# A change to a kernel

A Trainium2 kernel in raw Bass. Each change is traced through the code before it is run; then its result is given, and at the end why.

## The inputs

From the reference program:

~~~python
D_MODEL = 1024
BATCH = 1
SEQ = 512
DEPTH = 1
DEC_BATCH = 8
DEC_SEQ = 1
PAST_LEN = 1024
PAGE_SIZE = 128
LRU_WIDTH = D_MODEL
LRU_BLOCKS = 16
LRU_BLOCK = LRU_WIDTH // LRU_BLOCKS
CONV_W = 4
LRU_C = 8.0
N_HEADS = 16
N_KV = 4
GROUP = N_HEADS // N_KV
HEAD_DIM = 64
WINDOW = 128
NEG_INF = -1e30
N_GROUPS = 4
EXPERTS_PER_GROUP = 8
N_EXPERTS = N_GROUPS * EXPERTS_PER_GROUP
TOP_K = 2
EXPERT_FF = D_MODEL // 2
MOE_BLOCK = 128
ALPHA = (2 * DEPTH) ** 0.25
BETA = (8 * DEPTH) ** -0.25
LN_EPS = 1e-5
SPLITS = (LRU_WIDTH, LRU_WIDTH, N_HEADS * HEAD_DIM, N_KV * HEAD_DIM, N_KV * HEAD_DIM, D_MODEL, D_MODEL)
IN_WIDTH = sum(SPLITS)
kernel_name = "hawk_swa_sink_hiermoe_deepnorm_step"
~~~

The reference program's inputs, by name, type and shape:

~~~text
x_prompt: float32 [1, 512, 1024]
x_sample: float32 [8, 1, 1024]
cache_k: float32 [8, 128, 4, 64]
cache_v: float32 [8, 128, 4, 64]
state_conv: float32 [8, 3, 1024]
state_lru_h: float32 [8, 1024]
w_in: float32 [1024, 5632]
b_in: float32 [5632]
w_conv: float32 [4, 1024]
b_conv: float32 [1024]
w_rg: float32 [16, 64, 64]
b_rg: float32 [16, 64]
w_ig: float32 [16, 64, 64]
b_ig: float32 [16, 64]
lru_lambda: float32 [1024]
sinks: float32 [16]
w_lru_out: float32 [1024, 1024]
w_attn_out: float32 [1024, 1024]
w_o: float32 [1024, 1024]
ln1_g: float32 [1024]
ln1_b: float32 [1024]
w_group: float32 [1024, 4]
b_group: float32 [4]
w_router: float32 [1024, 32]
b_router: float32 [32]
w_gate: float32 [32, 1024, 512]
w_up: float32 [32, 1024, 512]
w_down: float32 [32, 512, 1024]
ln2_g: float32 [1024]
ln2_b: float32 [1024]
~~~

## The kernel

This version passes the check below. Parts that the changes do not touch are left out, as marked.

~~~python
from contextlib import ExitStack
import concourse.bass as bass
from concourse import mybir
F32 = mybir.dt.float32
F32R = mybir.dt.float32r
BF16 = mybir.dt.bfloat16
U32 = mybir.dt.uint32
I32 = mybir.dt.int32
ALU = mybir.AluOpType
ACT = mybir.ActivationFunctionType
AX = mybir.AxisListType
P = 128
D = 1024
KT = D // P
SEQ = 512
NS = 8
T = SEQ + NS
HT = T // 2
TT = 5
ROWS = [P, P, P, P, NS]
CONV = 4
NQ, NKV, GRP, HD, WIN = 16, 4, 4, 64, 128
NB = SEQ // WIN
NG, EPG = 4, 8
NE = NG * EPG
FF = D // 2
ALPHA = 2.0 ** 0.25
EPS = 1e-5
BIG = 1e30
# ... lines 30 to 32 left out
FARAWAY = 8192
# ... lines 34 to 39 left out
SLOT = 16384
# ... lines 41 to 51 left out
R_WCONV, R_BCONV, R_BRG, R_BIG, R_LAM, NVEC = 44, 76, 84, 92, 100, 108
# ... lines 53 to 76 left out
_place(23, ("ss",))
_place(24, ("sn",))
_place(25, ("st",))
# ... lines 80 to 85 stand in the diff
    STEPS.append(("tile", _t))
    STEPS += AFTER.get(_t, [])
def build(nc, A, O):
    ctx = ExitStack()
    with ctx:
        base = 16512
        def at(name, shape, dt, off):
# ... lines 93 to 111 left out
        vec = at("vec", [NVEC, P], F32, oC + 4096 * 5)
        st = at("st", [32, D], F32, oC + 4096 * 6)
# ... lines 114 to 147 left out
        cf = at("cf", [P, 8], F32, oJ + 2432)
        ncf = at("ncf", [P, 8], F32, oJ + 2464)
        lam = at("lam", [P, 4, 8], F32, oJ + 2496)
# ... lines 151 to 168 left out
        rb = at("rb", [P, NG + NE], F32, oJ + 3072 + 1152)
        st6 = at("st6", [P, 2, 2, 6], F32, oJ + 4480)
        mv = at("mv", [P, 3, 4], F32, oJ + 4608)
        ro = [oH]
        def rt(name, shape, dt=F32):
            n = 1
            for s in shape[1:]:
                n *= s
            t = at(name, shape, dt, ro[0])
            ro[0] += (n * (2 if dt == BF16 else 4) + 31) // 32 * 32
            return t
        lgG, lgE = rt("lgG", [P, TT, NG]), rt("lgE", [P, TT, NE])
        io4 = rt("io4", [P, NG])
        io32 = rt("io32", [P, NE])
        io128 = rt("io128", [P, P])
        io48 = rt("io48", [P, NBLK])
        tri = rt("tri", [P, P])
        triB = rt("triB", [P, P], BF16)
        oneB = rt("oneB", [P, P], BF16)
        valid = rt("valid", [P, TT])
        tokv = rt("tokv", [P, 2, TT])
        off = rt("off", [P, 1])
# ... lines 191 to 197 stand in the diff
        cum = rt("cum", [P, 4, NE])
        ov16 = rt("ov16", [P, NOV, NE])
        assert ro[0] <= oI
# ... lines 201 to 217 left out
        f0 = [at(f"f0{n}", [P, D], F32, 4096 * n) for n in range(TT)]
        f1 = [at(f"f1{n}", [P, D], F32, 4096 * (TT + n)) for n in range(TT)]
        z2 = [at(f"z2{n}", [P, D], F32, 3 * SLOT + 4096 * n) for n in range(3)]
        y_out = [at(f"yout{n}", [P, D], F32, 3 * SLOT + 12288 + 4096 * n) for n in range(2)]
        xr2 = [at(f"xr2{n}", [P, D], F32, 6 * SLOT + 4096 * n) for n in range(TT)]
        ln2G = at("ln2G", [P, D], F32, oI)
        ln2B = at("ln2B", [P, D], F32, oI + 4096)
        pair = [ctx.enter_context(nc.psum_tensor(f"ps{n}", [P, 2, 512], F32)) for n in range(4)]
        flat = [p[:, :, :].rearrange("p a b -> p (a b)") for p in pair]
        bank = [pair[n // 2][:, n % 2, :] for n in range(8)]
# ... lines 228 to 231 left out
        s_vec, s_st, s_wg, s_snk, s_snr = sem("vec_loaded"), sem("state_loaded"), sem("gate_w_loaded"), sem("sinks_loaded"), sem("row_sinks_loaded")
        s_x = [sem(f"token_tile_loaded{n}") for n in range(TT)]
# ... lines 234 to 239 left out
        s_cf = sem("decay_ready")
        s_lamE = sem("lambda_exp")
# ... lines 242 to 270 left out
        s_mix, s_z, s_sd = sem("sum_ready"), sem("ln_stats"), sem("ln_root")
        s_x1 = sem("x1_ready")
        s_x1o = [sem(f"x1_stored{n}") for n in range(2)]
        s_x1T, s_x1c, s_lg, s_lgc = sem("x1_T"), sem("x1_T_copied"), sem("logits"), sem("logits_kept")
        s_rd, s_re = sem("route_differences"), sem("route_exps")
        s_hot, s_pre, s_oh10, s_tab, s_tabc, s_tabo = sem("one_hots"), sem("ranks"), sem("slot_one_hots"), sem("tables"), sem("tables_kept"), sem("overflow_table")
        s_rcst, s_turn = sem("router_constants"), sem("pool_turn")
# ... lines 278 to 288 left out
        s_nr, s_nz, s_y2, s_y3 = sem("ln2_factors"), sem("ln2_normal"), sem("ln2_scaled"), sem("y_ready")
        s_yo = [sem(f"y_stored{n}") for n in range(2)]
        d_c, p_c = sem("dve_order"), sem("pool_order")
# ... lines 292 to 313 left out
        def _(sp):
            sp.dma_start(xrow[0][:, :], A["x_prompt"][0, 0:P, :]).then_inc(s_x[0], 16)
# ... lines 316 to 320 left out
            def half_chunk(hc):
# ... lines 322 to 325 left out
                if kind == "q":
                    p2, m = i // 4, (i % 4) // 2
                    for a in range(2):
                        for h in range(2):
                            sp.dma_start(dst[:, :, h * P + a * HD:h * P + (a + 1) * HD],
                                         w_q[:, :, p2, a, m * P + h * HD:m * P + (h + 1) * HD]).then_inc(s, 16)
# ... lines 332 to 338 left out
                    c = W_IN_COL.get(kind, 0) + i * P
                    sp.dma_start(dst[:, :, :], w[:, :, c:c + 256]).then_inc(s, 16)
            for n in range(1, 4):
# ... lines 342 to 347 stand in the diff
                blocks = src.rearrange("(k a) i j -> a i k j", a=2)
                for a in range(2):
                    sp.dma_start(dst[a * HD:(a + 1) * HD, :, a * HD:(a + 1) * HD], blocks[a, :, :, :]).then_inc(s_wg, 16)
            sp.dma_start(sk8[:, :], A["sinks"].rearrange("(a n) -> a n", a=1).to_broadcast([P, NQ])).then_inc(s_snk, 16)
# ... lines 352 to 371 left out
            for dst, src in ((lnG, A["ln1_g"]), (lnB, A["ln1_b"])):
                sp.dma_start(dst[:, :], src.rearrange("(a n) -> a n", a=1).to_broadcast([P, D])).then_inc(s_ln, 16)
            sp.wait_ge(s_rec, 8)
            sp.dma_start(wr[:, :, 0:NG], A["w_group"].rearrange("(k p) n -> p k n", p=P)).then_inc(s_ln, 16)
            sp.dma_start(wr[:, :, NG:], A["w_router"].rearrange("(k p) n -> p k n", p=P)).then_inc(s_ln, 16)
# ... lines 377 to 418 left out
            for dst, src in ((ln2G, A["ln2_g"]), (ln2B, A["ln2_b"])):
                sp.dma_start(dst[:, :], src.rearrange("(a n) -> a n", a=1).to_broadcast([P, D])).then_inc(s_l2, 16)
            sp.wait_ge(s_gup, NE - 2)
            for n in ORDER:
                sp.dma_start(xr2[n][0:ROWS[n], :], rows(x1_rows, n)).then_inc(s_xr, 16)
            sp.wait_ge(s_tabo, 1)
            n_over = sp.value_load(ovT[0:1, NOV:NOV + 1], min_val=0, max_val=NOV)
            with sp.If(n_over > 0):
                with sp.Fori(0, NOV) as i:
# ... lines 428 to 433 left out
                    sp.dma_start(slot[2][:, :, :].rearrange("p a b -> p (a b)"),
                                 A["w_down"][bass.ds(ex, 1), :, :].rearrange("e (p j) d -> p (e j d)", p=P)).then_inc(s_ov["w"], 16)
                sp.wait_ge(s_ov["free"], NOV + 1)
            for j in range(3):
                sp.wait_ge(s_sct[j], 16 * len(range(j, NE, 3)))
            for n in ORDER:
                sp.dma_start(f0[n][0:ROWS[n], :], rows(ff_rows[0], n)).then_inc(s_x[n], 16)
                sp.dma_start(f1[n][0:ROWS[n], :], rows(ff_rows[1], n)).then_inc(s_x[n], 16)
            for m, n in enumerate(ORDER):
                sp.wait_ge(s_y3, m + 1)
                dst = O["y_prompt"][0, n * P:(n + 1) * P, :] if n < 4 else O["y_sample"][:, 0, :]
                sp.dma_start(dst, y_out[m % 2][0:ROWS[n], :]).then_inc(s_yo[m % 2], 16)
            sp.wait_ge(s_yo[0], 48)
            sp.wait_ge(s_yo[1], 32)
            sp.wait_ge(s_x1o[0], 48)
# ... lines 449 to 454 left out
        def _(pool):
            gp = nc.gpsimd
            pc = [0]
            def link(ins):
                pc[0] += 1
                ins.then_inc(p_c, 1)
                pool.wait_ge(p_c, pc[0])
            def turn():
                pool.sem_inc(s_turn, 1)
            gp.memset(wrg[:, :, :], 0.0).then_inc(s_cst, 1)
            gp.memset(wig[:, :, :], 0.0).then_inc(s_cst, 1)
            link(gp.memset(ident[:, :], 0.0))
            gp.affine_select(out=ident[:, :], in_=ident[:, :], compare_op=ALU.not_equal, fill=1.0, base=0,
                             pattern=[[-1, P]], channel_multiplier=1).then_inc(s_cst, 1)
            gp.memset(xp[:, :, 0:3], 0.0).then_inc(s_cst, 1)
            gp.memset(epsT[:, :], EPS).then_inc(s_cst, 1)
# ... lines 471 to 473 left out
            gp.affine_select(out=mask[:, :], in_=mask[:, :], compare_op=ALU.is_ge, fill=-BIG * 8, base=WIN,
                             pattern=[[-1, 256]], channel_multiplier=1).then_inc(s_cst, 1)
# ... lines 476 to 485 left out
            pool.dma_start(O["k_win_sample"][:, 0:WIN - 1, :, :].rearrange("b w k d -> b (w k d)"),
                           A["cache_k"][:, 1:WIN, :, :].rearrange("b w k d -> b (w k d)")).then_inc(s_copy, 16)
            pool.dma_start(O["v_win_sample"][:, 0:WIN - 1, :, :].rearrange("b w k d -> b (w k d)"),
                           A["cache_v"][:, 1:WIN, :, :].rearrange("b w k d -> b (w k d)")).then_inc(s_copy, 16)
# ... lines 490 to 497 left out
            pool.dma_start(cK[:, :, :], A["cache_k"].rearrange("b w k d -> w b (k d)")).then_inc(s_ck, 16)
            pool.dma_start(cV[1:P, :, :], A["cache_v"][:, 1:WIN, :, :].rearrange("b w k d -> w b (k d)")).then_inc(s_cv_ld, 16)
# ... lines 500 to 505 left out
            gp.memset(qz[:, :, :], 0.0).then_inc(s_qz, 1)
            pool.wait_ge(s_ohv, 2)
            pool.dma_start(O["h_prompt"], oh[0:1, :]).then_inc(s_oh_out, 16)
            pool.dma_start(O["h_sample"], oh[1:NS + 1, :]).then_inc(s_oh_out, 16)
            pool.wait_ge(s_proj, NT)
            gp.memset(lgG[:, :, :], 0.0).then_inc(s_rcst, 1)
            gp.memset(lgE[:, :, :], 0.0).then_inc(s_rcst, 1)
            gp.iota(io4[:, :], [[1, NG]], base=0, channel_multiplier=0, allow_small_or_imprecise_dtypes=True).then_inc(s_rcst, 1)
            gp.iota(io32[:, :], [[1, NE]], base=0, channel_multiplier=0, allow_small_or_imprecise_dtypes=True).then_inc(s_rcst, 1)
# ... lines 515 to 521 stand in the diff
                                  pattern=[[1, P]], channel_multiplier=-1))
# ... lines 523 to 535 stand in the diff
            for j in range(BODY):
                link(gp.memset(xg[j][:, :], 0.0))
            pool.wait_ge(s_tabc, 3)
            def fetch(dst, index, signal):
                pool.indirect_dma_start(out=dst[:, :], out_offset=None, in_=x1_half,
                                        in_offset=bass.IndirectOffsetOnAxis(ap=index[:, 0:1], axis=0),
                                        bounds_check=2 * T - 1, oob_is_err=False).then_inc(signal, 16)
            def store(src, index, signal):
                pool.indirect_dma_start(out=ff_half, out_offset=bass.IndirectOffsetOnAxis(ap=index[:, 0:1], axis=0),
                                        in_=src[:, :], in_offset=None,
                                        bounds_check=4 * T - 1, oob_is_err=False).then_inc(signal, 16)
            def gather(i, c, first=False):
# ... lines 548 to 550 left out
                gp.tensor_copy(idG[j][:, :], tabG[:, bass.ds(e, 1)]).then_inc(s_ig, 1)
# ... lines 552 to 554 left out
            def scatter(i, c):
# ... lines 556 to 558 left out
                gp.tensor_copy(idD[j][:, :], tabD[:, bass.ds(e, 1)]).then_inc(s_id, 1)
# ... lines 560 to 577 left out
            with pool.If(n_over > 0):
# ... lines 579 to 581 left out
                with pool.Fori(0, NOV) as i:
                    pool.wait_ge(s_ov["free"], i + 1)
                    gp.tensor_copy(idG[0][:, :], tabG[:, bass.ds(i + NE, 1)]).then_inc(s_ov["ix"], 1)
                    gp.tensor_copy(idD[0][:, :], tabD[:, bass.ds(i + NE, 1)]).then_inc(s_ov["ix"], 1)
# ... lines 586 to 588 left out
                    pool.wait_ge(s_ov["ye"], i + 1)
                    turn()
# ... lines 591 to 597 stand in the diff
                if m == 1:
                    pool.wait_ge(s_y3, 1)
                if m >= 2:
                    pool.wait_ge(s_yo[m % 2], 16 * (m // 2))
                gp.tensor_tensor(y_out[m % 2][0:r, :], z2[m % 3][0:r, :], ln2B[0:r, :], ALU.add).then_inc(s_y3, 1)
        @block.tensor
        def _(pe):
# ... lines 605 to 614 left out
            for n in range(TT):
                r = ROWS[n]
                pe.wait_ge(s_x[n], 16)
# ... lines 618 to 757 left out
            def vectors_t():
                pe.wait_ge(s_vec, 16 * 11)
                nc.tensor.transpose(bank[4][:, 0:NVEC], vec[:, :], ident[0:NVEC, 0:NVEC]).then_inc(s_vT, 1)
                pe.wait_ge(s_st, 32)
# ... lines 762 to 773 stand in the diff
                    kv()
                elif what == "oc":
# ... lines 776 to 782 left out
                elif what == "pv":
                    attend(*args)
                elif what == "sk":
                    cache_t(*args)
                elif what == "ss":
                    sample_scores()
                elif what == "st":
# ... lines 790 to 804 stand in the diff
                        pe.wait_ge(s_lo, NT + k + 1)
                    lo = woL[k // 4][:, k % 4, :]
                    for p, (x, w) in enumerate(((mgH, woH[:, k, :]), (mgH, lo), (mgL, woH[:, k, :]))):
# ... lines 808 to 815 stand in the diff
                    pe.wait_ge(s_x1c, m)
# ... lines 817 to 822 stand in the diff
                for k in range(KT):
                    last = mm(bank[6 + k2][0:r, 0:NG + NE], x1T[k2][:, k, 0:r], wr[:, k, :], start=(k == 0), stop=(k == KT - 1))
# ... lines 825 to 838 stand in the diff
                    mm(bank[7][:, n * NE:(n + 1) * NE], oneB[:, :], hotB[:, m, :], start=False, stop=(m == n - 1))
            for m in range(TT):
                last = mm(bank[7][:, TT * NE:(TT + 1) * NE], oneB[:, :], hotB[:, m, :], start=(m == 0), stop=(m == TT - 1))
# ... lines 842 to 913 left out
            with pe.If(n_over > 0):
                with pe.Fori(0, NOV) as i:
# ... lines 916 to 922 left out
                    transpose_gu(gu[0], s_ov["gt"])
                    pe.wait_ge(s_ov["h"], i + 1)
# ... lines 925 to 934 stand in the diff
                        last = mm(pair[m % 2][0:r, h, :], ident[0:r, 0:r], f[n][0:r, h * 512:(h + 1) * 512], start=(k == 0), stop=(k == 1))
                last.then_inc(s_mix, 1)
# ... lines 937 to 956 stand in the diff
                sc.activation(xTh[:, :, n * P:n * P + r], flat[n % 2].rearrange("p (k c) -> p k c", k=KT)[:, :, 0:r],
                              ACT.Copy).then_inc(s_xh, 1)
# ... lines 959 to 963 left out
            def read_tile(t):
# ... lines 965 to 971 left out
                if kind == "lx":
# ... lines 973 to 977 left out
                    sc.activation(xp[:, i, 3 + SEQ + 3:XPW:CONV], ps[:, 1, SEQ - HT:HT], ACT.Identity, bias=bias).then_inc(s_eva, 1)
# ... lines 979 to 1085 left out
            for step in STEPS:
                what, args = step[0], step[1:]
# ... lines 1088 to 1115 left out
            def root_of(m, before):
                r = ROWS[ORDER[m]]
                act.wait_ge(s_z, before + m + 1)
                sc.activation(mv[0:r, m % 3, 2:3], mv[0:r, m % 3, 1:2], ACT.Sqrt, bias=epsT[0:r, :]).then_inc(s_sd, 1)
            def x1_t(m):
                r = ROWS[ORDER[m]]
                act.wait_ge(s_x1T, m + 1)
                if m >= 2:
# ... lines 1124 to 1138 stand in the diff
                if c >= 3:
                    act.wait_ge(s_gt, e - 2)
                sc.activation(gu[j][:, :], bank[1 + j], ACT.Copy).then_inc(s_gue, 1)
# ... lines 1142 to 1178 left out
            def normalise(m):
                r = ROWS[ORDER[m]]
                act.wait_ge(s_nr, m + 1)
                sc.activation(z2[m % 3][0:r, :], z2[m % 3][0:r, :], ACT.Identity, scale=mv[0:r, m % 3, 3:4],
# ... lines 1183 to 1189 stand in the diff
        def _(dve):
            v = nc.vector
            dc = [0]
            def mark(ins):
                dc[0] += 1
                ins.then_inc(d_c, 1)
                return dc[0]
            def link(ins):
                dve.wait_ge(d_c, mark(ins))
            def split_x(n):
                r = ROWS[n]
                dve.wait_ge(s_xh, n + 1)
                v.tensor_tensor(xTl[:, :, n * P:n * P + r], flat[n % 2].rearrange("p (k c) -> p k c", k=KT)[:, :, 0:r],
                                xTh[:, :, n * P:n * P + r].bitcast(F32), ALU.subtract).then_inc(s_xl, 1)
            def w_lo(t):
                dve.wait_ge(s_hi, t + 1)
                v.tensor_tensor(wcol(t, rawL), wcol(t, raw), whi(t).bitcast(F32), ALU.subtract).then_inc(s_lo, 1)
# ... lines 1207 to 1211 left out
            v.tensor_copy(col[:, :], bank[4][:, 0:NVEC]).then_inc(s_col, 1)
# ... lines 1213 to 1215 left out
            la = col[:, R_LAM:R_LAM + 8]
            link(v.tensor_scalar(lam[:, 2, :], la, -1.0, None, ALU.mult))
            v.tensor_tensor(lam[:, 0, :], lam[:, 2, :], la, ALU.max).then_inc(s_lam, 1)
            dve.wait_ge(s_stT, 1)
            stp = bank[5][:, 0:256].rearrange("p (k r) -> p k r", k=KT)
            for j in range(3):
# ... lines 1222 to 1242 stand in the diff
                                       in1=woH[:, k, :].bitcast(F32), op0=ALU.mult, op1=ALU.subtract).then_inc(s_lo, 1)
            def conv(i):
                dve.wait_ge(*emptied(i))
# ... lines 1246 to 1395 left out
            def read_tile(t):
                kind, i = TILES[t]
                if kind == "ly":
# ... lines 1399 to 1408 left out
                    v.tensor_tensor(recL[:, i, 0:T], yb[:, :], recH[:, i, 0:T].bitcast(F32), ALU.subtract).then_inc(s_rec, 1)
# ... lines 1410 to 1416 left out
                elif kind == "ao":
# ... lines 1418 to 1424 left out
                    v.tensor_tensor(mgL[:, i, 0:T], sg[:, i % 4, :], mgH[:, i, :].bitcast(F32), ALU.subtract).then_inc(s_mg, 1)
            for t in range(2, AHEAD):
                w_lo(t)
            for step in STEPS:
                what, args = step[0], step[1:]
                if what == "tile":
                    t = args[0]
                    if t + AHEAD < NT:
                        w_lo(t + AHEAD)
# ... lines 1434 to 1439 stand in the diff
                    gated(*args)
                elif what == "sq":
                    square(*args)
# ... lines 1443 to 1470 left out
            def norm_stats(z, r, k):
                v.bn_stats(st6[0:r, k % 2, 0, :], z[0:r, 0:512]).then_inc(d_c, 1)
                dc[0] += 1
                link(v.bn_stats(st6[0:r, k % 2, 1, :], z[0:r, 512:D]))
                v.bn_aggr(mv[0:r, k, 0:2], st6[0:r, k % 2, :, :]).then_inc(s_z, 1)
            def stats1(m):
                n = ORDER[m]
                r = ROWS[n]
                z, k = z1[m % 2], m % 3
                dve.wait_ge(s_mix, m + 1)
                dve.wait_ge(s_x[n], 32)
                if m == 0:
                    dve.wait_ge(s_proj, NT)
                link(v.scalar_tensor_tensor(out=z[0:r, :], in0=xre[m % 2][0:r, :], scalar=ALPHA, in1=flat[m % 2][0:r, :],
                                            op0=ALU.mult, op1=ALU.add))
                norm_stats(z, r, k)
            def scale1(m):
                r, z, k = ROWS[ORDER[m]], z1[m % 2], m % 3
                dve.wait_ge(s_ln, 96)
                dve.wait_ge(s_z, m + 1)
                link(v.scalar_tensor_tensor(out=z[0:r, :], in0=z[0:r, :], scalar=mv[0:r, k, 0:1], in1=lnG[0:r, :],
                                            op0=ALU.subtract, op1=ALU.mult))
                dve.wait_ge(s_sd, m + 1)
                link(v.reciprocal(mv[0:r, k, 3:4], mv[0:r, k, 2:3]))
                if m >= 2:
                    dve.wait_ge(s_x1o[m % 2], 16 * (m // 2))
                    dve.wait_ge(s_x1T, m - 1)
# ... lines 1498 to 1576 stand in the diff
            link(v.tensor_tensor(f[5], f[5], f[0], ALU.subtract))
            link(v.tensor_tensor(f[5], f[5], f[7], ALU.mult))
            link(v.tensor_tensor(f[5], f[5], f[0], ALU.add))
            def along(x, n):
                return x.rearrange("p (t a) -> p t a", a=1).to_broadcast([P, TT, n])
            def of_tokens(io, n):
                return io.rearrange("p (a n) -> p a n", a=1).to_broadcast([P, TT, n])
            dve.wait_ge(s_x1o[1], 32)
            for k in range(2):
                ts = slice(k * TT, (k + 1) * TT)
                v.tensor_tensor(rk[:, ts, :], of_tokens(io128[:, :], P), along(f[4][:, ts], P), ALU.is_equal).then_inc(d_c, 1)
# ... lines 1588 to 1638 left out
                    dve.wait_ge(s_ov["h1"], i + 1)
                    v.tensor_tensor(hT[0][:, :, :], sgm[0][:, :, :], t4[:, :, CAP:P], ALU.mult).then_inc(s_ov["h"], 1)
# ... lines 1641 to 1651 stand in the diff
                r, k = ROWS[ORDER[m]], m % 3
                dve.wait_ge(s_sd, TT + m + 1)
                link(v.reciprocal(mv[0:r, k, 3:4], mv[0:r, k, 2:3]))
                v.scalar_tensor_tensor(out=mv[0:r, k, 0:1], in0=mv[0:r, k, 0:1], scalar=-1.0, in1=mv[0:r, k, 3:4],
                                       op0=ALU.mult, op1=ALU.mult).then_inc(s_nr, 1)
            def scale2(m):
                r, z = ROWS[ORDER[m]], z2[m % 3]
# ... lines 1659 to 1671 stand in the diff
_OUTS = [("y_prompt", (1, SEQ, D)), ("y_sample", (NS, 1, D)),
         ("k_win_prompt", (1, WIN, NKV, HD)), ("v_win_prompt", (1, WIN, NKV, HD)),
         ("conv_prompt", (1, CONV - 1, D)), ("h_prompt", (1, D)),
         ("k_win_sample", (NS, WIN, NKV, HD)), ("v_win_sample", (NS, WIN, NKV, HD)),
         ("conv_sample", (NS, CONV - 1, D)), ("h_sample", (NS, D))]
# ... lines 1677 to 1687 left out
~~~

## The check

Each version is built for the chip and then run in the instruction-level simulator with its race detector on. The run must end, and the outputs must be finite and agree with the reference within bounds. A version can fail by a data race, a semaphore race, a deadlock, NaN or inf, wrong values, a read of memory that it has not written, or a refusal by the build. The simulator fills memory that was never written with NaN and refuses most reads of bytes that still belong to an earlier tile. The race detector takes semaphore waits and drains, with what follows from them, as order. Queue order serves between TensorE's matmuls and transposes, except in the row-tile case below; on another engine it does not order a compute instruction's write after an earlier compute instruction's read, whatever the distance. It also counts as data races, when nothing orders them, two engines on one PSUM bank and 32-partition quadrant, reads included; two matmuls from different row tiles of one tiling mode into one bank and quadrant; and two Pool instructions in which different Q7 cores both read or both write the same 16 partitions, the cores being counted from each operand's start partition. A wait on an engine's compute instruction covers its earlier compute instructions. Most reads of SBUF or PSUM bytes last written under another tensor's name are refused, padding included.

## Change 1, to the kernel above

~~~diff
--- before.py
+++ after.py
@@ -80,6 +80,7 @@
 _place(26, ("sp",))
 for _k in range(KT):
     _place(FIRST["ga"] + 11 + _k // 2, ("wo", _k))
+EARLY, LATE = slice(0, 3), slice(3, TT)
 ORDER = [TT - 1] + list(range(TT - 1))
 STEPS = []
 for _t in range(NT):
@@ -191,7 +192,8 @@
         w5 = [rt(f"w5{n}", [P, TT]) for n in range(8)]
         w10 = [rt(f"w10{n}", [P, 2, TT]) for n in range(8)]
         g20 = [rt(f"g20{n}", [P, TT, NG]) for n in range(3)]
-        e160 = [rt(f"e160{n}", [P, TT, NE]) for n in range(2)]
+        e160 = [rt("e160", [P, TT, NE])]
+        e320 = [rt(f"e320{n}", [P, 2 * TT, NE]) for n in range(2)]
         esel = rt("esel", [P, TT, NE])
         hot = rt("hot", [P, 2, TT, NE])
         hotB = rt("hotB", [P, TT, NE], BF16)
@@ -342,6 +344,20 @@
                 sp.dma_start(xrow[n][:, :], A["x_prompt"][0, n * P:(n + 1) * P, :]).then_inc(s_x[n], 16)
             sp.dma_start(xrow[4][0:NS, :], A["x_sample"][:, 0, :]).then_inc(s_x[4], 16)
             half_chunk(0)
+            b_rows = A["b_in"].rearrange("(r c) -> r c", c=P)
+            sp.dma_start(vec[0:16, :], b_rows[0:16, :]).then_inc(s_vec, 16)
+            bq = A["b_in"][2 * D:3 * D].rearrange("(P a h c) -> P a h c", P=2, a=2, h=4)
+            for p2 in range(2):
+                for a in range(2):
+                    sp.dma_start(vec[16 + 4 * p2:20 + 4 * p2, a * HD:(a + 1) * HD], bq[p2, a, :, :]).then_inc(s_vec, 16)
+            sp.dma_start(vec[24:44, :], b_rows[24:44, :]).then_inc(s_vec, 16)
+            sp.dma_start(vec[R_WCONV:R_BCONV, :], A["w_conv"].rearrange("j (k c) -> (j k) c", c=P)).then_inc(s_vec, 16)
+            sp.dma_start(vec[R_BCONV:R_BRG, :], A["b_conv"].rearrange("(k c) -> k c", c=P)).then_inc(s_vec, 16)
+            sp.dma_start(vec[R_BRG:R_BIG, :], A["b_rg"].rearrange("(k a) c -> k (a c)", a=2)).then_inc(s_vec, 16)
+            sp.dma_start(vec[R_BIG:R_LAM, :], A["b_ig"].rearrange("(k a) c -> k (a c)", a=2)).then_inc(s_vec, 16)
+            sp.dma_start(vec[R_LAM:NVEC, :], A["lru_lambda"].rearrange("(k c) -> k c", c=P)).then_inc(s_vec, 16)
+            sp.dma_start(st[0:24, :], A["state_conv"].rearrange("b j d -> (b j) d")).then_inc(s_st, 16)
+            sp.dma_start(st[24:32, :], A["state_lru_h"]).then_inc(s_st, 16)
             half_chunk(1)
             sp.wait_ge(s_cst, 2)
             for dst, src in ((wrg, A["w_rg"]), (wig, A["w_ig"])):
@@ -515,7 +531,9 @@
             gp.iota(io128[:, :].rearrange("p (a b) -> p a b", a=2), [[0, 2], [1, CAP]], base=0, channel_multiplier=0,
                     allow_small_or_imprecise_dtypes=True).then_inc(s_rcst, 1)
             gp.iota(io48[:, :], [[1, NBLK]], base=0, channel_multiplier=0, allow_small_or_imprecise_dtypes=True).then_inc(s_rcst, 1)
-            gp.iota(tokv[:, :, :], [[0, 2], [2 * P, TT]], base=-FARAWAY, channel_multiplier=2,
+            gp.iota(tokv[:, :, 0:1], [[0, 2], [0, 1]], base=2 * SEQ - FARAWAY, channel_multiplier=2,
+                    allow_small_or_imprecise_dtypes=True).then_inc(s_rcst, 1)
+            gp.iota(tokv[:, :, 1:TT], [[0, 2], [2 * P, TT - 1]], base=-FARAWAY, channel_multiplier=2,
                     allow_small_or_imprecise_dtypes=True).then_inc(s_rcst, 1)
             link(gp.memset(tri[:, :], 1.0))
             link(gp.affine_select(out=tri[:, :], in_=tri[:, :], compare_op=ALU.is_gt, fill=0.0, base=0,
@@ -523,13 +541,13 @@
             gp.tensor_copy(triB[:, :], tri[:, :]).then_inc(s_rcst, 1)
             gp.memset(oneB[:, :], 1.0).then_inc(s_rcst, 1)
             link(gp.memset(valid[:, :], 1.0))
-            gp.affine_select(out=valid[:, TT - 1:TT], in_=valid[:, TT - 1:TT], compare_op=ALU.is_gt, fill=0.0, base=NS,
+            gp.affine_select(out=valid[:, 0:1], in_=valid[:, 0:1], compare_op=ALU.is_gt, fill=0.0, base=NS,
                              pattern=[[0, 1]], channel_multiplier=-1).then_inc(s_rcst, 1)
-            pool.wait_ge(s_rcst, 10)
+            pool.wait_ge(s_rcst, 11)
             gp.memset(off[0:CAP, :], float(FARAWAY)).then_inc(s_rcst, 1)
-            pool.wait_ge(s_rcst, 11)
+            pool.wait_ge(s_rcst, 12)
             gp.memset(off[CAP:P, :], float(FARAWAY + 1)).then_inc(s_rcst, 1)
-            pool.wait_ge(s_rcst, 12)
+            pool.wait_ge(s_rcst, 13)
             pool.wait_ge(s_x1o[0], 48)
             pool.wait_ge(s_x1o[1], 32)
             pool.wait_ge(s_lg, TT)
@@ -591,7 +609,7 @@
                     store(ys[0], idD[0], s_ov["sc"])
                     pool.wait_ge(s_ov["sc"], i * 16 + 16)
                     pool.sem_inc(s_ov["free"], 1)
-            for m, n in enumerate(ORDER):
+            for m, n in enumerate(ORDER[:-1]):
                 r = ROWS[n]
                 pool.wait_ge(s_l2, 32)
                 pool.wait_ge(s_y2, m + 1)
@@ -762,12 +780,11 @@
                 for k in range(KT):
                     last = nc.tensor.transpose(bank[5][:, k * 32:(k + 1) * 32], st[:, k * P:(k + 1) * P], ident[0:32, 0:32])
                 last.then_inc(s_stT, 1)
+            vectors_t()
             for step in STEPS:
                 what, args = step[0], step[1:]
                 if what == "tile":
                     tile(*args)
-                    if args[0] == 0:
-                        vectors_t()
                 elif what == "gate":
                     gate(*args)
                 elif what == "kv":
@@ -790,15 +807,15 @@
                     sample_t()
                 elif what == "sp":
                     sample_pv()
-            def mix(m):
+            def mix(m, ks=range(KT)):
                 n = ORDER[m]
                 cols = slice(n * P, n * P + ROWS[n])
                 out = pair[m % 2]
-                if m < 2:
+                if ks[0] == 0 and m < 2:
                     pe.wait_ge(*emptied(NT - 2 + m))
-                else:
+                elif ks[0] == 0:
                     pe.wait_ge(s_z, m - 1)
-                for k in range(KT):
+                for k in ks:
                     if m == 0:
                         pe.wait_ge(s_mg, k + 1)
                         pe.wait_ge(s_hi, NT + k + 1)
@@ -808,8 +825,9 @@
                         for h in range(2):
                             last = mm(out[0:ROWS[n], h, :], x[:, k, cols], w[:, h * 512:(h + 1) * 512],
                                       start=(k == 0 and p == 0), stop=(k == KT - 1 and p == 2))
-                last.then_inc(s_mix, 1)
-            def logits(m):
+                if ks[-1] == KT - 1:
+                    last.then_inc(s_mix, 1)
+            def x1_t(m):
                 r, k2 = ROWS[ORDER[m]], m % 2
                 pe.wait_ge(s_x1, m + 1)
                 if m >= 1:
@@ -817,6 +835,8 @@
                 for k in range(KT):
                     last = nc.tensor.transpose(flat[2][:, k * P:k * P + r], x1[k2][0:r, k * P:(k + 1) * P], ident[0:r, 0:r])
                 last.then_inc(s_x1T, 1)
+            def logits(m):
+                r, k2 = ROWS[ORDER[m]], m % 2
                 pe.wait_ge(s_x1c, m + 1)
                 if m >= 2:
                     pe.wait_ge(s_lgc, 2 * m - 2)
@@ -825,14 +845,22 @@
                 last.then_inc(s_lg, 1)
             mix(0)
             mix(1)
-            for m in range(TT):
-                if m + 2 < TT:
-                    logits(m)
-                    mix(m + 2)
-                else:
-                    logits(m)
-            pe.wait_ge(s_rcst, 12)
-            pe.wait_ge(s_hot, 1)
+            x1_t(0)
+            mix(2)
+            logits(0)
+            x1_t(1)
+            mix(3)
+            logits(1)
+            x1_t(2)
+            mix(4, range(KT // 2))
+            logits(2)
+            x1_t(3)
+            mix(4, range(KT // 2, KT))
+            logits(3)
+            x1_t(4)
+            logits(4)
+            pe.wait_ge(s_rcst, 13)
+            pe.wait_ge(s_hot, 2)
             for n in range(TT):
                 mm(bank[7][:, n * NE:(n + 1) * NE], triB[:, :], hotB[:, n, :], start=True, stop=(n == 0))
                 for m in range(n):
@@ -925,10 +953,11 @@
                     product_down(bank[5], hT[0], slot[2], s_ov["y"])
             for m, n in enumerate(ORDER):
                 r = ROWS[n]
-                pe.wait_ge(s_x[n], 64)
                 if m == 0:
                     pe.wait_ge(s_ye, NE)
-                if m >= 2:
+                    continue
+                pe.wait_ge(s_x[n], 64)
+                if m >= 3:
                     pe.wait_ge(s_z, TT + m - 1)
                 for h in range(2):
                     for k, f in enumerate((f0, f1)):
@@ -937,20 +966,6 @@
         @block.scalar
         def _(act):
             sc = nc.scalar
-            b_rows = A["b_in"].rearrange("(r c) -> r c", c=P)
-            act.dma_start(vec[0:16, :], b_rows[0:16, :]).then_inc(s_vec, 16)
-            bq = A["b_in"][2 * D:3 * D].rearrange("(P a h c) -> P a h c", P=2, a=2, h=4)
-            for p2 in range(2):
-                for a in range(2):
-                    act.dma_start(vec[16 + 4 * p2:20 + 4 * p2, a * HD:(a + 1) * HD], bq[p2, a, :, :]).then_inc(s_vec, 16)
-            act.dma_start(vec[24:44, :], b_rows[24:44, :]).then_inc(s_vec, 16)
-            act.dma_start(vec[R_WCONV:R_BCONV, :], A["w_conv"].rearrange("j (k c) -> (j k) c", c=P)).then_inc(s_vec, 16)
-            act.dma_start(vec[R_BCONV:R_BRG, :], A["b_conv"].rearrange("(k c) -> k c", c=P)).then_inc(s_vec, 16)
-            act.dma_start(vec[R_BRG:R_BIG, :], A["b_rg"].rearrange("(k a) c -> k (a c)", a=2)).then_inc(s_vec, 16)
-            act.dma_start(vec[R_BIG:R_LAM, :], A["b_ig"].rearrange("(k a) c -> k (a c)", a=2)).then_inc(s_vec, 16)
-            act.dma_start(vec[R_LAM:NVEC, :], A["lru_lambda"].rearrange("(k c) -> k c", c=P)).then_inc(s_vec, 16)
-            act.dma_start(st[0:24, :], A["state_conv"].rearrange("b j d -> (b j) d")).then_inc(s_st, 16)
-            act.dma_start(st[24:32, :], A["state_lru_h"]).then_inc(s_st, 16)
             for n in range(TT):
                 r = ROWS[n]
                 act.wait_ge(s_xT, n + 1)
@@ -1124,15 +1139,19 @@
                     act.wait_ge(s_lg, m - 1)
                 sc.activation(x1T[m % 2][:, :, 0:r], flat[2].rearrange("p (k c) -> p k c", k=KT)[:, :, 0:r], ACT.Copy).then_inc(s_x1c, 1)
             act.wait_ge(s_cst, 5)
+            def routing_exps(part, ts):
+                act.wait_ge(s_rd, 2 * part + 1)
+                sc.activation(g20[0][:, ts, :], g20[0][:, ts, :], ACT.Exp).then_inc(s_re, 1)
+                act.wait_ge(s_rd, 2 * part + 2)
+                sc.activation(w5[3][:, ts], w5[3][:, ts], ACT.Exp).then_inc(s_re, 1)
             root_of(0, 0)
             for m in range(TT):
+                x1_t(m)
+                if m == TT - 2:
+                    routing_exps(0, EARLY)
                 if m + 1 < TT:
                     root_of(m + 1, 0)
-                x1_t(m)
-            act.wait_ge(s_rd, 1)
-            sc.activation(g20[0][:, :, :], g20[0][:, :, :], ACT.Exp).then_inc(s_re, 1)
-            act.wait_ge(s_rd, 2)
-            sc.activation(w5[3][:, :], w5[3][:, :], ACT.Exp).then_inc(s_re, 1)
+            routing_exps(1, LATE)
             def copy_gu(i, c):
                 e, j = i * BODY + c, c % 3
                 act.wait_ge(s_gup, e + 1)
@@ -1183,7 +1202,8 @@
                               bias=mv[0:r, m % 3, 0:1]).then_inc(s_nz, 1)
             root_of(0, TT)
             for m in range(TT):
-                normalise(m)
+                if m + 1 < TT:
+                    normalise(m)
                 if m + 1 < TT:
                     root_of(m + 1, TT)
         @block.vector
@@ -1222,21 +1242,22 @@
                 ins = v.tensor_copy(xp[:, :, 3 + SEQ + j:XPW:CONV], stp[:, :, j:24:3])
             ins.then_inc(s_stc, 1)
             v.tensor_copy(h0[:, :, :], stp[:, :, 24:32]).then_inc(s_stc, 1)
-            dve.wait_ge(s_lamE, 1)
-            z_, s_, q_, p_ = lam[:, 1, :], lam[:, 0, :], lam[:, 3, :], cf[:, :]
-            link(v.tensor_scalar(s_, z_, 2.0, None, ALU.add))
-            link(v.reciprocal(s_, s_))
-            link(v.tensor_tensor(s_, s_, z_, ALU.mult))
-            link(v.tensor_tensor(q_, s_, s_, ALU.mult))
-            link(v.tensor_scalar(p_, q_, 1.0 / 17, 1.0 / 15, ALU.mult, ALU.add))
-            for n in (13, 11, 9, 7, 5, 3, 1):
-                link(v.tensor_tensor(p_, p_, q_, ALU.mult))
-                link(v.tensor_scalar(p_, p_, 1.0 / n, None, ALU.add))
-            link(v.tensor_tensor(p_, p_, s_, ALU.mult))
-            link(v.tensor_scalar(lam[:, 2, :], lam[:, 2, :], 0.0, None, ALU.max))
-            link(v.scalar_tensor_tensor(out=q_, in0=p_, scalar=2.0, in1=lam[:, 2, :], op0=ALU.mult, op1=ALU.add))
-            link(v.tensor_scalar(cf[:, :], q_, -8.0, None, ALU.mult))
-            v.tensor_scalar(ncf[:, :], q_, 8.0, None, ALU.mult).then_inc(s_cf, 1)
+            def decay_rates():
+                dve.wait_ge(s_lamE, 1)
+                z_, s_, q_, p_ = lam[:, 1, :], lam[:, 0, :], lam[:, 3, :], cf[:, :]
+                link(v.tensor_scalar(s_, z_, 2.0, None, ALU.add))
+                link(v.reciprocal(s_, s_))
+                link(v.tensor_tensor(s_, s_, z_, ALU.mult))
+                link(v.tensor_tensor(q_, s_, s_, ALU.mult))
+                link(v.tensor_scalar(p_, q_, 1.0 / 17, 1.0 / 15, ALU.mult, ALU.add))
+                for n in (13, 11, 9, 7, 5, 3, 1):
+                    link(v.tensor_tensor(p_, p_, q_, ALU.mult))
+                    link(v.tensor_scalar(p_, p_, 1.0 / n, None, ALU.add))
+                link(v.tensor_tensor(p_, p_, s_, ALU.mult))
+                link(v.tensor_scalar(lam[:, 2, :], lam[:, 2, :], 0.0, None, ALU.max))
+                link(v.scalar_tensor_tensor(out=q_, in0=p_, scalar=2.0, in1=lam[:, 2, :], op0=ALU.mult, op1=ALU.add))
+                link(v.tensor_scalar(cf[:, :], q_, -8.0, None, ALU.mult))
+                v.tensor_scalar(ncf[:, :], q_, 8.0, None, ALU.mult).then_inc(s_cf, 1)
             def wo_lo(k):
                 dve.wait_ge(s_hi, NT + k + 1)
                 v.scalar_tensor_tensor(out=woL[k // 4][:, k % 4, :], in0=wo_raw[k // 4][:, k % 4, :], scalar=0.5,
@@ -1434,6 +1455,8 @@
                     kind, i = TILES[t]
                     if kind == "lx":
                         conv(i)
+                    if t == 0:
+                        decay_rates()
                     if kind in ("ly", "lo", "ao"):
                         read_tile(t)
                 elif what == "gate":
@@ -1498,79 +1521,91 @@
                 v.scalar_tensor_tensor(out=x1[m % 2][0:r, :], in0=z[0:r, :], scalar=mv[0:r, k, 3:4], in1=lnB[0:r, :],
                                        op0=ALU.mult, op1=ALU.add).then_inc(s_x1, 1)
             def keep_logits(m):
-                n = ORDER[m]
-                r = ROWS[n]
+                r = ROWS[ORDER[m]]
                 dve.wait_ge(s_lg, m + 1)
-                dve.wait_ge(s_rcst, 12)
-                v.tensor_tensor(lgG[0:r, n, :], bank[6 + m % 2][0:r, 0:NG], rb[0:r, 0:NG], ALU.add).then_inc(s_lgc, 1)
-                v.tensor_tensor(lgE[0:r, n, :], bank[6 + m % 2][0:r, NG:NG + NE], rb[0:r, NG:], ALU.add).then_inc(s_lgc, 1)
-            for m in range(TT):
-                stats1(m)
-                scale1(m)
-                if m:
-                    keep_logits(m - 1)
-            keep_logits(TT - 1)
-            dve.wait_ge(s_lgc, 2 * TT)
+                dve.wait_ge(s_rcst, 13)
+                v.tensor_tensor(lgG[0:r, m, :], bank[6 + m % 2][0:r, 0:NG], rb[0:r, 0:NG], ALU.add).then_inc(s_lgc, 1)
+                v.tensor_tensor(lgE[0:r, m, :], bank[6 + m % 2][0:r, NG:NG + NE], rb[0:r, NG:], ALU.add).then_inc(s_lgc, 1)
             def wide(ap, n):
-                return ap.rearrange("p (t a) -> p t a", a=1).to_broadcast([P, TT, n])
-            def first_hot(x, n, io, big, out):
-                best, idx = big
+                return ap.rearrange("p (t a) -> p t a", a=1).to_broadcast([P, ap.shape[1], n])
+            def first_hot(x, n, io, best, idx, out):
                 link(v.tensor_reduce(best, x, AX.X, ALU.max))
                 link(v.tensor_tensor(out, x, wide(best, n), ALU.is_equal))
                 link(v.tensor_scalar(out, out, -64.0, 64.0, ALU.mult, ALU.add))
-                io3 = io[:, :].rearrange("p (a n) -> p a n", a=1).to_broadcast([P, TT, n])
+                io3 = io[:, :].rearrange("p (a n) -> p a n", a=1).to_broadcast([P, x.shape[1], n])
                 link(v.tensor_tensor(out, out, io3, ALU.add))
                 link(v.tensor_reduce(idx, out, AX.X, ALU.min))
                 link(v.tensor_tensor(out, io3, wide(idx, n), ALU.is_equal))
-            grp = lgG[:, :, :]
-            link(v.tensor_reduce(w5[0][:, :], grp, AX.X, ALU.max))
-            v.tensor_tensor(g20[0][:, :, :], grp, wide(w5[0][:, :], NG), ALU.subtract).then_inc(s_rd, 1)
-            first_hot(grp, NG, io4, (w5[1][:, :], w5[2][:, :]), g20[1][:, :, :])
-            link(v.tensor_scalar(g20[2][:, :, :], g20[1][:, :, :], BIG, -BIG, ALU.mult, ALU.add))
-            def per_expert(ap):
-                return ap.rearrange("p t (g a) -> p (t g) a", a=1).to_broadcast([P, TT * NG, EPG])
-            e3 = lgE[:, :, :].rearrange("p t (g e) -> p (t g) e", g=NG)
-            sel3 = esel[:, :, :].rearrange("p t (g e) -> p (t g) e", g=NG)
-            link(v.tensor_tensor(sel3, e3, per_expert(g20[1][:, :, :]), ALU.mult))
-            link(v.tensor_tensor(sel3, sel3, per_expert(g20[2][:, :, :]), ALU.add))
             k0, k1 = hot[:, 0, :, :], hot[:, 1, :, :]
-            first_hot(esel[:, :, :], NE, io32, (w5[1][:, :], w10[0][:, 0, :]), k0)
-            link(v.scalar_tensor_tensor(out=esel[:, :, :], in0=k0, scalar=-2.0 * BIG, in1=esel[:, :, :], op0=ALU.mult, op1=ALU.add))
-            first_hot(esel[:, :, :], NE, io32, (w5[2][:, :], w10[0][:, 1, :]), k1)
-            v.tensor_tensor(w5[3][:, :], w5[2][:, :], w5[1][:, :], ALU.subtract).then_inc(s_rd, 1)
-            link(v.tensor_tensor(e160[0][:, :, :], k0, k1, ALU.add))
-            v.tensor_tensor(hotB[:, :, :], e160[0][:, :, :], wide(valid[:, :], NE), ALU.mult).then_inc(s_hot, 1)
-            dve.wait_ge(s_re, 2)
+            def choose(ts):
+                nt = ts.stop - ts.start
+                grp = lgG[:, ts, :]
+                link(v.tensor_reduce(w5[0][:, ts], grp, AX.X, ALU.max))
+                v.tensor_tensor(g20[0][:, ts, :], grp, wide(w5[0][:, ts], NG), ALU.subtract).then_inc(s_rd, 1)
+                first_hot(grp, NG, io4, w5[1][:, ts], w5[2][:, ts], g20[1][:, ts, :])
+                link(v.tensor_scalar(g20[2][:, ts, :], g20[1][:, ts, :], BIG, -BIG, ALU.mult, ALU.add))
+                def per_expert(ap):
+                    return ap.rearrange("p t (g a) -> p (t g) a", a=1).to_broadcast([P, nt * NG, EPG])
+                e3 = lgE[:, ts, :].rearrange("p t (g e) -> p (t g) e", g=NG)
+                sel3 = esel[:, ts, :].rearrange("p t (g e) -> p (t g) e", g=NG)
+                link(v.tensor_tensor(sel3, e3, per_expert(g20[1][:, ts, :]), ALU.mult))
+                link(v.tensor_tensor(sel3, sel3, per_expert(g20[2][:, ts, :]), ALU.add))
+                first_hot(esel[:, ts, :], NE, io32, w5[1][:, ts], w10[0][:, 0, ts], k0[:, ts, :])
+                link(v.scalar_tensor_tensor(out=esel[:, ts, :], in0=k0[:, ts, :], scalar=-2.0 * BIG, in1=esel[:, ts, :],
+                                            op0=ALU.mult, op1=ALU.add))
+                first_hot(esel[:, ts, :], NE, io32, w5[2][:, ts], w10[0][:, 1, ts], k1[:, ts, :])
+                v.tensor_tensor(w5[3][:, ts], w5[2][:, ts], w5[1][:, ts], ALU.subtract).then_inc(s_rd, 1)
+                link(v.tensor_tensor(e160[0][:, ts, :], k0[:, ts, :], k1[:, ts, :], ALU.add))
+                v.tensor_tensor(hotB[:, ts, :], e160[0][:, ts, :], wide(valid[:, ts], NE), ALU.mult).then_inc(s_hot, 1)
+            for m in range(TT - 1):
+                stats1(m)
+                scale1(m)
+                if m >= 2:
+                    keep_logits(m - 2)
+            keep_logits(2)
+            dve.wait_ge(s_lgc, 6)
+            choose(EARLY)
+            for k in range(2):
+                link(v.tensor_tensor(w10[2][:, k, :], tokv[:, k, :], valid[:, :], ALU.mult))
+            link(v.tensor_copy(w10[3][:, 0, :], w10[2][:, 0, :]))
+            link(v.scalar_tensor_tensor(out=w10[3][:, 1, :], in0=valid[:, :], scalar=2.0 * T, in1=w10[2][:, 1, :], op0=ALU.mult, op1=ALU.add))
+            stats1(TT - 1)
+            scale1(TT - 1)
+            keep_logits(3)
+            keep_logits(4)
+            dve.wait_ge(s_lgc, 2 * TT)
+            choose(LATE)
+            dve.wait_ge(s_re, 4)
             link(v.tensor_reduce(w5[4][:, :], g20[0][:, :, :], AX.X, ALU.add))
             link(v.scalar_tensor_tensor(out=w5[4][:, :], in0=w5[3][:, :], scalar=1.0, in1=w5[4][:, :], op0=ALU.add, op1=ALU.mult))
             link(v.reciprocal(w5[4][:, :], w5[4][:, :]))
             link(v.tensor_tensor(w10[1][:, 0, :], w5[4][:, :], valid[:, :], ALU.mult))
             link(v.tensor_tensor(w10[1][:, 1, :], w10[1][:, 0, :], w5[3][:, :], ALU.mult))
-            for k in range(2):
-                link(v.tensor_tensor(w10[2][:, k, :], tokv[:, k, :], valid[:, :], ALU.mult))
-            link(v.tensor_copy(w10[3][:, 0, :], w10[2][:, 0, :]))
-            link(v.scalar_tensor_tensor(out=w10[3][:, 1, :], in0=valid[:, :], scalar=2.0 * T, in1=w10[2][:, 1, :], op0=ALU.mult, op1=ALU.add))
             dve.wait_ge(s_pre, 1)
             link(v.tensor_copy(cum[:, 0, :], bank[7][:, TT * NE:(TT + 1) * NE]))
-            def floor64(x, tmp):
+            def floor64(x):
                 link(v.tensor_scalar(x, x, 1.0 / CAP, 0.5 / CAP - 0.5, ALU.mult, ALU.add))
                 link(v.tensor_scalar(x, x, 12582912.0, None, ALU.add))
                 link(v.tensor_scalar(x, x, -12582912.0, None, ALU.add))
             link(v.tensor_scalar(cum[:, 1, :], cum[:, 0, :], 1.0, -1.0, ALU.max, ALU.add))
-            floor64(cum[:, 1, :], None)
+            floor64(cum[:, 1, :])
             link(v.memset(cum[:, 3, :], 1.0))
             link(v.tensor_tensor_scan(cum[:, 2, :], cum[:, 3, :], cum[:, 1, :], 0.0, ALU.mult, ALU.add))
             link(v.tensor_tensor(cum[:, 3, :], cum[:, 2, :], cum[:, 1, :], ALU.subtract))
-            pre = bank[7][:, 0:TT * NE].rearrange("p (t e) -> p t e", t=TT)
-            base3 = cum[:, 3, :].rearrange("p (a e) -> p a e", a=1).to_broadcast([P, TT, NE])
-            for k, hk in ((0, k0), (1, k1)):
-                link(v.tensor_tensor(e160[0][:, :, :], hk, pre, ALU.mult))
-                link(v.tensor_reduce(w10[4][:, k, :], e160[0][:, :, :], AX.X, ALU.add))
-                link(v.tensor_tensor(e160[1][:, :, :], hk, base3, ALU.mult))
-                link(v.tensor_reduce(w10[5][:, k, :], e160[1][:, :, :], AX.X, ALU.add))
+            pre = bank[7][:, 0:TT * NE].rearrange("p (a n) -> p a n", a=1).to_broadcast([P, 2, TT * NE])
+            base3 = cum[:, 3, :].rearrange("p (a e) -> p a e", a=1).to_broadcast([P, 2 * TT, NE])
+            hot10 = hot[:, :, :, :].rearrange("p k t e -> p (k t) e")
+            f45 = [w10[n][:, :, :].rearrange("p k t -> p (k t)") for n in (4, 5)]
+            v.tensor_tensor(e320[0][:, :, :].rearrange("p (k t) e -> p k (t e)", k=2),
+                            hot[:, :, :, :].rearrange("p k t e -> p k (t e)"), pre, ALU.mult).then_inc(d_c, 1)
+            dc[0] += 1
+            link(v.tensor_tensor(e320[1][:, :, :], hot10, base3, ALU.mult))
+            v.tensor_reduce(f45[0], e320[0][:, :, :], AX.X, ALU.add).then_inc(d_c, 1)
+            dc[0] += 1
+            link(v.tensor_reduce(f45[1], e320[1][:, :, :], AX.X, ALU.add))
             f = [w[:, :, :].rearrange("p k t -> p (k t)") for w in w10]
             link(v.tensor_copy(f[6], f[4]))
-            floor64(f[6], None)
+            floor64(f[6])
             link(v.scalar_tensor_tensor(out=f[4], in0=f[6], scalar=-float(CAP), in1=f[4], op0=ALU.mult, op1=ALU.add))
             link(v.tensor_scalar(f[7], f[6], 1.0, None, ALU.min))
             link(v.scalar_tensor_tensor(out=f[5], in0=f[5], scalar=float(NE - 1), in1=f[6], op0=ALU.add, op1=ALU.add))
@@ -1641,11 +1676,17 @@
             def stats2(m):
                 n = ORDER[m]
                 r, z, k = ROWS[n], z2[m % 3], m % 3
-                dve.wait_ge(s_mix, TT + m + 1)
                 dve.wait_ge(s_xr, 16 * TT)
                 if m >= 3:
                     dve.wait_ge(s_y3, m - 2)
-                link(v.scalar_tensor_tensor(out=z[0:r, :], in0=xr2[n][0:r, :], scalar=ALPHA, in1=flat[m % 2][0:r, :],
+                if m:
+                    dve.wait_ge(s_mix, TT + m)
+                    rows_sum = flat[m % 2][0:r, :]
+                else:
+                    dve.wait_ge(s_x[n], 64)
+                    link(v.tensor_tensor(f0[n][0:r, :], f0[n][0:r, :], f1[n][0:r, :], ALU.add))
+                    rows_sum = f0[n][0:r, :]
+                link(v.scalar_tensor_tensor(out=z[0:r, :], in0=xr2[n][0:r, :], scalar=ALPHA, in1=rows_sum,
                                             op0=ALU.mult, op1=ALU.add))
                 norm_stats(z, r, k)
             def factors(m):
@@ -1659,13 +1700,24 @@
                 dve.wait_ge(s_l2, 32)
                 dve.wait_ge(s_nz, m + 1)
                 v.tensor_tensor(z[0:r, :], z[0:r, :], ln2G[0:r, :], ALU.mult).then_inc(s_y2, 1)
+            def finish(m):
+                r, z, k = ROWS[ORDER[m]], z2[m % 3], m % 3
+                dve.wait_ge(s_z, TT + m + 1)
+                link(v.scalar_tensor_tensor(out=z[0:r, :], in0=z[0:r, :], scalar=mv[0:r, k, 0:1], in1=ln2G[0:r, :],
+                                            op0=ALU.subtract, op1=ALU.mult))
+                dve.wait_ge(s_sd, TT + m + 1)
+                link(v.reciprocal(mv[0:r, k, 3:4], mv[0:r, k, 2:3]))
+                dve.wait_ge(s_yo[m % 2], 16 * (m // 2))
+                v.scalar_tensor_tensor(out=y_out[m % 2][0:r, :], in0=z[0:r, :], scalar=mv[0:r, k, 3:4], in1=ln2B[0:r, :],
+                                       op0=ALU.mult, op1=ALU.add).then_inc(s_y3, 1)
             stats2(0)
             factors(0)
-            for m in range(TT):
-                if m + 1 < TT:
-                    stats2(m + 1)
+            for m in range(TT - 1):
+                stats2(m + 1)
+                if m + 1 < TT - 1:
                     factors(m + 1)
                 scale2(m)
+            finish(TT - 1)
 _INS = ["x_prompt", "x_sample", "cache_k", "cache_v", "state_conv", "state_lru_h", "w_in", "b_in", "w_conv", "b_conv",
         "w_rg", "b_rg", "w_ig", "b_ig", "lru_lambda", "sinks", "w_lru_out", "w_attn_out", "w_o", "ln1_g", "ln1_b",
         "w_group", "b_group", "w_router", "b_router", "w_gate", "w_up", "w_down", "ln2_g", "ln2_b"]
~~~

### Trace

1. The hunks, in order.
- `EARLY, LATE` are slices 0:3 and 3:5.
- `e160` keeps one tile, and `e320` adds two of [P, 10, 32].
- The `vec` and `st` loads move from the scalar queue to SP (`s_vec`, `s_st`).
- `tokv` is split into two iotas, `valid` zeroes column 0, and `s_rcst` goes from 12 to 13.
- The Pool's final loop runs over `ORDER[:-1]`.
- `vectors_t()` precedes the steps (banks 4, 5).
- `mix` takes `ks`, `x1_t` is split from `logits`, and the PE order is new; `s_hot` is awaited at 2.
- The PE's final loop skips m=0.
- ACT gets `routing_exps`, a new root order, and no `normalise(4)`.
- DVE gets `decay_rates` later, `choose(ts)` twice, logits stored by m, and merged k-products.
- `stats2(0)` adds on DVE, and `finish(4)` on DVE replaces scale, normalise and Pool add; it increments `s_y3`.

2. Loads. The `s_vec` increments are 1 + 4 + 1 + 5 = 11, matching `s_vec, 16 * 11`; `s_st` gets 32. The names, rows and destinations are unchanged. SP issues them after `half_chunk(0)` without waiting for PE, so the earlier `vectors_t()` has its data on the way. `decay_rates` comes after `conv(0)` if tile 0 is "lx". The lines of `conv` and `tile` that use banks or `s_cf` are left out, and nothing printed ties banks 4 and 5 to tile 0.

3. Constants. The `s_rcst` order is lgG, lgE, io4, io32, io128, io48, tokv, tokv, triB, oneB, valid = 11; the two halves of `off` make 12 and 13. The waits 11, 12, 13 agree. Column 0 of `tokv` is 1024 - 8192 + 2p, which is token 512+p, the sample tile that ORDER puts first. Column c is 256(c-1) + 2p - 8192, prompt tile c-1. `valid[:, 0:1]` keeps p < 8, and rows 8 to 127 of the logits at index 0 are memset zeros. The permutation is consistent.

4. Space. The net growth is 2·2560 - 640 = 4480 bytes under `assert ro[0] <= oI`. `oH`, `oI` and several tiles are left out, so no total can be formed.

5. Could the first phase deadlock? PE runs x1_t(0), mix(2), logits(0), x1_t(1), mix(3), logits(1), x1_t(2), mix(4a), logits(2), x1_t(3), mix(4b), logits(3), x1_t(4), logits(4).
- m=0: `s_x1` 1 comes from scale1(0), after root_of(0). ACT then does x1_t(0) and root_of(1), so scale1(1) proceeds.
- Middle: stats1(3) needs `s_mix` 4. mix(3) needs `s_z` 2, and x1_t(1) needs `s_x1` 2. All come earlier. keep_logits(2) needs `s_lg` 3; before it PE needs `s_z` 3 and `s_lgc` 2, both given.
- Last: ACT's routing_exps(0) needs `s_rd` 2 from choose(EARLY), which DVE runs before stats1(4). root_of(4) follows it, and scale1(4) waits for that root. logits(4) needs `s_lgc` 6, reached before choose(EARLY).
No cycle appears.

6. PSUM in this phase. mix(4a) writes pair 0 after `s_z` 3, past stats1(2)'s read. Its second half continues with start false while only banks 4 to 7 are touched between. logits(3) overwrites bank 7 after `s_lgc` 4, both adds of keep_logits(1). x1_t(m) waits for `s_x1c` m. The rank matmuls wait for `s_hot` 2, after keep_logits(3) has finished. Clean.

7. `choose`. EARLY and LATE write disjoint columns of `w5`, `g20`, `esel` and `hot`. ACT's exponentials of columns 0:3 do not meet DVE's 3:5, and `dve.wait_ge(s_re, 4)` precedes the sum. `s_rd` and `s_hot` are incremented by DVE alone. Each link waits for the running `d_c` count. The merged products give shapes [P, 2, 160] and [P, 10, 32]; the first has a single PSUM input, `pre`, and the link on the second product covers both. The next pair of reductions is covered likewise.

8. Final sums. PE starts at m=1, so `s_mix` is TT+m, as `stats2` waits. Pair 1 is reused at m=3 after `s_z` TT+2, which is stats2(1); pair 0 at m=4 after TT+3. `stats2(0)` waits for `s_x[4]` 64, both loads landed, and PE no longer reads `f0[4]`. That closes.

9. `finish(4)` inputs. `z2[1]` is rewritten by stats2(4) after `s_y3` 2, past Pool's read for m=1. Mean and variance wait on `s_z` TT+5; the root is given by root_of(4, TT). `y_out[0]` is written after `s_yo[0]` reaches 32, so the stores of m=0 and m=2 are done.

10. `s_y3` now has two writers. Pool increments it for m=0..3 with `... ALU.add).then_inc(s_y3, 1)`; DVE increments it in `finish(4)`. SP does `sp.wait_ge(s_y3, m + 1)` before each store. Is Pool's m=3 increment ordered before DVE's? DVE, after scale2(3) issues the fourth `s_y2`, waits for `s_z` 10, `s_sd` 10 and `s_yo[0]` 32. The last implies only that SP passed `s_y3` 3, so Pool's m=0, 1, 2 are done. Pool's m=3 add waits for `s_y2` 4 and `s_yo[1]` 16; nothing on DVE waits for its completion.

11. With numbers: `s_y3` stands at 3 while Pool is in its m=3 add over 1024 columns, and DVE may finish and make it 4. SP's `s_y3 >= 4` for m=3 then passes, and it stores `y_out[1]` while Pool may still be writing it. The wait can be met by either increment. In the old version all five increments came from Pool, so the count named the tile. Wait 5 is safe, as it needs both.

12. Weighing. The routing phase, PSUM reuse and counts close on printed lines; bank use by tile 0 and the space total stay unprinted. The fault is the shared `s_y3`: two unordered increments under a wait for 4, present on every schedule as a missing order even where timing is kind. The unordered store of `y_out[1]` is its consequence, so a semaphore race is the expected first report, with a data race as runner-up.

Verdict before the run: it fails with a semaphore race (chance of passing: 6 in 100).

### Result

The version failed with a semaphore race.

~~~text
SemaphoreRace: SP (I-579) waits for semaphore $251 y_ready >= 4, which can be met by Pool (I-1050) (incremented it to 4) and also by DVE (I-8221) (incremented it to 5): on hardware the wait may pass after either.
~~~

## Trying a fix

Steps 10 and 11 found it. The `y_ready` wait for 4 is SP's before storing `y_out[1]` for m=3; Pool (I-1050) makes 4 in its m=3 add, DVE (I-8221) makes 5 in `finish(4)`. The repair can put DVE's increment after Pool's fourth, so `finish` should await it.

~~~diff
--- before.py
+++ after.py
@@ -1709,4 +1709,5 @@
                 link(v.reciprocal(mv[0:r, k, 3:4], mv[0:r, k, 2:3]))
                 dve.wait_ge(s_yo[m % 2], 16 * (m // 2))
+                dve.wait_ge(s_y3, m)
                 v.scalar_tensor_tensor(out=y_out[m % 2][0:r, :], in0=z[0:r, :], scalar=mv[0:r, k, 3:4], in1=ln2B[0:r, :],
                                        op0=ALU.mult, op1=ALU.add).then_inc(s_y3, 1)
~~~

With m=4 the new wait asks for Pool's four increments, so DVE's fifth follows everything that SP's waits for 1 to 4 count. Pool's fourth add needs `s_y2` 4, issued by `scale2(3)` before `finish(4)`, and the earlier store of `y_out[1]`; neither needs DVE's last instruction, so no cycle arises. No count or space changes. The remaining risk is a second fault that the first one hid, in the routing phase or on left-out lines. Chance of passing: 85 in 100.

The patched version passed the check.

The run confirms that the added `dve.wait_ge(s_y3, m)`, 4 for `finish(4)`, closes the missing order and that no deadlock or hidden second fault shows in this check; the patched version was not run on a chip. The patch cures the fault. It gives up one overlap: DVE's last write, to `y_out[0]`, can no longer run beside Pool's m=3 add into `y_out[1]`.

## Why change 1 failed

The rule is that of semaphore waits for at least a count: an increment that the wait did not count is safe when it is ordered after the wait, or after the increments that the wait counted. DVE's had neither order. Before change 1, Pool made all five increments, so the count named the tile.

A chip could be harmed: by the code, SP could store `y_out[1]` while Pool still writes it. Not run.

The trace in hindsight. The verdict before the run was right, and steps 10 and 11 decided it. Step 4 misstates a sum: "2·2560 - 640 = 4480 bytes". Each `e320` tile is 10·32·4 = 1280 bytes, so two add 2560, and one 640-byte `e160` tile goes: 1920 bytes net. The build accepted the kernel, which settles the space doubt of step 4. Step 2 leaves the earlier `vectors_t()` and the later `decay_rates` resting on left-out lines. The patched version keeps both and passes, so those doubts are settled for the check.

To carry over. When some of a semaphore's increments move to another engine, check for every wait for at least a count that each increment which it does not count is ordered after the wait, or after the increments that it counts.
